# A change to a kernel

A Trainium2 kernel in Tile. Each change is traced through the code before it is run; then its result is given, and at the end why.

## The reference

~~~python
import jax, jax.numpy as jnp
from jax import lax
import numpy as np
D_MODEL = 1024
BATCH = 1
SEQ = 1024
DEPTH = 1
HEAD_DIM = 64
NA_HEADS = 8
NB_HEADS = 8
NB_KV_HEADS = 2
GRID_W = 64
NA_KH_MAX = 8
NA_KW = 16
WIN = 128
BLOCK = 128
ROPE_THETA = 10000.0
D_FF = 2816
EPS = 1e-6
WIDTH_A = NA_HEADS * HEAD_DIM
WIDTH_BQ = NB_HEADS * HEAD_DIM
WIDTH_BKV = NB_KV_HEADS * HEAD_DIM
D_IN = 3 * WIDTH_A + WIDTH_BQ + 2 * WIDTH_BKV + 2 * D_MODEL
SPLITS = (WIDTH_A, 2 * WIDTH_A, 3 * WIDTH_A,
          3 * WIDTH_A + WIDTH_BQ,
          3 * WIDTH_A + WIDTH_BQ + WIDTH_BKV,
          3 * WIDTH_A + WIDTH_BQ + 2 * WIDTH_BKV,
          3 * WIDTH_A + WIDTH_BQ + 2 * WIDTH_BKV + D_MODEL)
kernel_name = "hybrid_natten_swa_gated_macaron"
def rms_norm(x, g):
    xf = x.astype(jnp.float32)
    y = xf * lax.rsqrt(jnp.mean(xf * xf, axis=-1, keepdims=True) + EPS)
    return (y * g.astype(jnp.float32)).astype(x.dtype)
def swiglu(x, w_gate, w_up, w_down):
    return (jax.nn.silu(x @ w_gate) * (x @ w_up)) @ w_down
def rope(x, pos):
    half = x.shape[-1] // 2
    inv = ROPE_THETA ** (-jnp.arange(half, dtype=jnp.float32) / half)
    ang = pos.astype(jnp.float32)[:, None] * inv[None, :]
    cos = jnp.cos(ang)[None, :, None, :]
    sin = jnp.sin(ang)[None, :, None, :]
    x1 = x[..., :half].astype(jnp.float32)
    x2 = x[..., half:].astype(jnp.float32)
    out = jnp.concatenate([x1 * cos - x2 * sin, x2 * cos + x1 * sin], axis=-1)
    return out.astype(x.dtype)
def neighbourhood_attention_2d(q, k, v, rpb):
    B, T, H, dh = q.shape
    rows = T // GRID_W
    kh = min(NA_KH_MAX, rows)
    q = q.reshape(B, rows, GRID_W, H, dh)
    k = k.reshape(B, rows, GRID_W, H, dh)
    v = v.reshape(B, rows, GRID_W, H, dh)
    cols = jnp.arange(GRID_W)
    col_start = jnp.clip(cols - NA_KW // 2, 0, GRID_W - NA_KW)
    col_idx = col_start[:, None] + jnp.arange(NA_KW)[None, :]
    col_off = col_idx - cols[:, None] + (NA_KW - 1)
    rpb = rpb.astype(jnp.float32)
    scale = dh ** -0.5
    def row_block(args):
        r, q_r = args
        rs = jnp.clip(r - kh // 2, 0, rows - kh)
        k_slab = lax.dynamic_slice_in_dim(k, rs, kh, axis=1)
        v_slab = lax.dynamic_slice_in_dim(v, rs, kh, axis=1)
        k_g = k_slab[:, :, col_idx]
        v_g = v_slab[:, :, col_idx]
        row_off = rs + jnp.arange(kh) - r + (NA_KH_MAX - 1)
        bias = rpb[:, row_off[None, :, None], col_off[:, None, :]]
        s = jnp.einsum('bchd,bicjhd->bhcij', q_r, k_g).astype(jnp.float32) * scale
        s = s + bias[None]
        p = jax.nn.softmax(s.reshape(B, H, GRID_W, kh * NA_KW), axis=-1)
        p = p.reshape(B, H, GRID_W, kh, NA_KW).astype(v.dtype)
        return jnp.einsum('bhcij,bicjhd->bchd', p, v_g)
    out = lax.map(row_block, (jnp.arange(rows), jnp.moveaxis(q, 1, 0)))
    return jnp.moveaxis(out, 0, 1).reshape(B, T, H * dh)
def windowed_gqa_sink(q, k, v, sink):
    B, T, Hq, dh = q.shape
    Hkv = k.shape[2]
    G = Hq // Hkv
    nb = T // BLOCK
    qb = q.reshape(B, nb, BLOCK, Hkv, G, dh)
    def band(a):
        ap = jnp.pad(a, ((0, 0), (BLOCK, BLOCK), (0, 0), (0, 0)))
        ab = ap.reshape(B, nb + 2, BLOCK, Hkv, dh)
        return jnp.concatenate([ab[:, :-2], ab[:, 1:-1], ab[:, 2:]], axis=2)
    kb = band(k)
    vb = band(v)
    qpos = jnp.arange(nb)[:, None] * BLOCK + jnp.arange(BLOCK)[None, :]
    kpos = jnp.arange(nb)[:, None] * BLOCK - BLOCK + jnp.arange(3 * BLOCK)[None, :]
    kp = kpos[:, None, :]
    mask = (jnp.abs(qpos[:, :, None] - kp) <= WIN) & (kp >= 0) & (kp < T)
    s = jnp.einsum('bnqhgd,bnkhd->bnhgqk', qb, kb).astype(jnp.float32) * (dh ** -0.5)
    s = jnp.where(mask[None, :, None, None], s, -jnp.inf)
    sink_l = sink.astype(jnp.float32).reshape(Hkv, G)[None, None, :, :, None, None]
    m = jnp.maximum(jnp.max(s, axis=-1, keepdims=True), sink_l)
    e = jnp.exp(s - m)
    p = e / (jnp.sum(e, axis=-1, keepdims=True) + jnp.exp(sink_l - m))
    o = jnp.einsum('bnhgqk,bnkhd->bnqhgd', p.astype(v.dtype), vb)
    return o.reshape(B, T, Hq * dh)
def setup_inputs(seed: int = 0) -> dict:
    key = jax.random.key(seed)
    ks = jax.random.split(key, 20)
    f32 = jnp.float32
    def w(k, shape, fan_in):
        return jax.random.normal(k, shape, f32) * (fan_in ** -0.5)
    def gain(k, shape):
        return 1.0 + 0.02 * jax.random.normal(k, shape, f32)
    return {
        "x": jax.random.normal(ks[0], (BATCH, SEQ, D_MODEL), f32),
        "ffn1_norm": gain(ks[1], (DEPTH, D_MODEL)),
        "ffn1_w_gate": w(ks[2], (DEPTH, D_MODEL, D_FF), D_MODEL),
        "ffn1_w_up": w(ks[3], (DEPTH, D_MODEL, D_FF), D_MODEL),
        "ffn1_w_down": w(ks[4], (DEPTH, D_FF, D_MODEL), D_FF),
        "mix_norm": gain(ks[5], (DEPTH, D_MODEL)),
        "w_in": w(ks[6], (DEPTH, D_MODEL, D_IN), D_MODEL),
        "na_rpb": 0.1 * jax.random.normal(ks[7], (DEPTH, NA_HEADS, 2 * NA_KH_MAX - 1, 2 * NA_KW - 1), f32),
        "sink_logit": 0.5 * jax.random.normal(ks[8], (DEPTH, NB_HEADS), f32),
        "w_branch_a": w(ks[9], (DEPTH, WIDTH_A, D_MODEL), WIDTH_A),
        "w_branch_b": w(ks[10], (DEPTH, WIDTH_BQ, D_MODEL), WIDTH_BQ),
        "w_out": w(ks[11], (DEPTH, D_MODEL, D_MODEL), D_MODEL),
        "ffn2_norm": gain(ks[12], (DEPTH, D_MODEL)),
        "ffn2_w_gate": w(ks[13], (DEPTH, D_MODEL, D_FF), D_MODEL),
        "ffn2_w_up": w(ks[14], (DEPTH, D_MODEL, D_FF), D_MODEL),
        "ffn2_w_down": w(ks[15], (DEPTH, D_FF, D_MODEL), D_FF),
        "final_norm": gain(ks[16], (D_MODEL,)),
    }
def reference(x, ffn1_norm, ffn1_w_gate, ffn1_w_up, ffn1_w_down, mix_norm, w_in, na_rpb,
              sink_logit, w_branch_a, w_branch_b, w_out, ffn2_norm, ffn2_w_gate, ffn2_w_up,
              ffn2_w_down, final_norm):
    B, T, _ = x.shape
    pos = jnp.arange(T)
    h = x
    for l in range(DEPTH):
        h = h + 0.5 * swiglu(rms_norm(h, ffn1_norm[l]), ffn1_w_gate[l], ffn1_w_up[l], ffn1_w_down[l])
        u = rms_norm(h, mix_norm[l])
        z = u @ w_in[l]
        qa, ka, va, qb, kb, vb, ga, gb = jnp.split(z, SPLITS, axis=-1)
        qa = qa.reshape(B, T, NA_HEADS, HEAD_DIM)
        ka = ka.reshape(B, T, NA_HEADS, HEAD_DIM)
        va = va.reshape(B, T, NA_HEADS, HEAD_DIM)
        ya = neighbourhood_attention_2d(qa, ka, va, na_rpb[l])
        qb = rope(qb.reshape(B, T, NB_HEADS, HEAD_DIM), pos)
        kb = rope(kb.reshape(B, T, NB_KV_HEADS, HEAD_DIM), pos)
        vb = vb.reshape(B, T, NB_KV_HEADS, HEAD_DIM)
        yb = windowed_gqa_sink(qb, kb, vb, sink_logit[l])
        merged = jax.nn.sigmoid(ga) * (ya @ w_branch_a[l]) + jax.nn.sigmoid(gb) * (yb @ w_branch_b[l])
        h = h + merged @ w_out[l]
        h = h + 0.5 * swiglu(rms_norm(h, ffn2_norm[l]), ffn2_w_gate[l], ffn2_w_up[l], ffn2_w_down[l])
    return rms_norm(h, final_norm)
_drawn_inputs = setup_inputs
def setup_inputs(seed=0):
    import zlib
    import numpy as np
    out = dict(_drawn_inputs(seed))
    spreads = {}
    factors = {'ffn1_norm': 6.131,
     'mix_norm': 8.0,
     'na_rpb': 7.705,
     'sink_logit': 8.0,
     'ffn2_norm': 7.302,
     'final_norm': 2.86}
    for name, (base, spread) in spreads.items():
        noise = np.random.default_rng([zlib.crc32(name.encode()), seed]).standard_normal(out[name].shape)
        drawn = base * np.exp(spread * noise) if base else spread * noise
        out[name] = __import__('jax').numpy.asarray(drawn.astype(out[name].dtype))
    for name, factor in factors.items():
        out[name] = (out[name] * factor).astype(out[name].dtype)
    return out
~~~

## The kernel

This version passes the check below. Parts that the changes do not touch are left out, as marked.

~~~python
from contextlib import ExitStack
import numpy as np
import concourse.bass as bass
import concourse.tile as tile
from concourse import mybir
from concourse.masks import make_identity
from concourse._compat import with_exitstack
F32 = mybir.dt.float32
F32R = mybir.dt.float32r
AF = mybir.ActivationFunctionType
ALU = mybir.AluOpType
P = 128
T = 1024
D = 1024
NC8 = D // P
NTT = T // P
FF = 2816
NF = FF // P
HD = 64
GW = 64
ROWS = T // GW
NEG = -1.0e30
BIG = 1.0e38
# ... lines 24 to 28 left out
def trunk_kernel(ctx, tc, x, n1, wg1, wu1, wd1, nm, win, rpb, sink, wa, wb, wo,
                 n2, wg2, wu2, wd2, nf, c_rope, c_mask_a, c_mask_b, out):
    nc = tc.nc
    x2 = x.rearrange("b t d -> (b t) d")
    out2 = out.rearrange("b t d -> (b t) d")
    const = ctx.enter_context(tc.tile_pool(name="const", bufs=1))
    main = ctx.enter_context(tc.tile_pool(name="main", bufs=1))
    ps = ctx.enter_context(tc.tile_pool(name="ps", bufs=4, space=bass.MemoryType.PSUM))
    dram = ctx.enter_context(tc.tile_pool(name="dram", bufs=1, space=bass.MemoryType.DRAM))
    uid = [0]
    def nm_(s):
        uid[0] += 1
        return f"{s}_{uid[0]}"
    ident = const.tile([P, P], F32, name="ident")
    make_identity(nc, ident)
# ... lines 44 to 51 stand in the diff
        return main.tile([P, 1024], F32, tag="raw", bufs=4, name=nm_("raw"))
    def xs4():
        return main.tile([P, 1024], F32, tag="xs", bufs=2, name=nm_("xs"))
    def ws4():
        return main.tile([P, 1024], F32R, tag="ws", bufs=8, name=nm_("ws"))
    def split(dst_hi, dst_lo, src, eng=None):
        nc.scalar.copy(dst_hi, src)
        (eng or nc.vector).tensor_tensor(dst_lo, src, f32v(dst_hi), op=ALU.subtract)
    def load_split(h, l, src_ap, a, b):
        n = a * b
        r = raw4()
# ... lines 63 to 65 left out
    def w_cols(w, c0, n=P):
        return w[:, c0:c0 + n].rearrange("(c p) f -> p c f", p=P)
    def load_w(w, c0):
        return load_split(ws4(), ws4(), w_cols(w, c0), w.shape[0] // P, P)
    class Operand:
# ... lines 71 to 74 left out
        def half(self, c, n):
            return self.hi(c)[:, n * 512:(n + 1) * 512], self.lo(c)[:, n * 512:(n + 1) * 512]
        def tile(self, c, t):
            return self.hi(c)[:, t * P:(t + 1) * P], self.lo(c)[:, t * P:(t + 1) * P]
    u = Operand()
    def load_gain(g):
        gb = const.tile([P, 1152], F32, tag="gain", bufs=1, name=nm_("gain"))
        nc.sync.dma_start(gb[:, :D], g.partition_broadcast(P))
        return gb[:, :D]
# ... lines 84 to 86 left out
        nc.scalar.activation(xs, h, AF.Square, accum_out=st[:, 0:1])
# ... lines 88 to 92 left out
    def turned(xs):
        pts = []
        for half in range(2):
            pt = bank("d")
# ... lines 97 to 100 left out
    def to_operand(t, xs):
        for half, pt in enumerate(turned(xs)):
            cs = slice(half * 4, half * 4 + 4)
            ls = slice(8 + half * 4, 12 + half * 4)
            split(ar[:, cs, t * P:(t + 1) * P], ar[:, ls, t * P:(t + 1) * P], pt)
    def mm3(banks, first, last, lhs, rhs, **kw):
        for b, r in zip(banks, rhs):
            nc.tensor.matmul(b, lhs[0], r[0], start=first, stop=False, **kw)
        for b, r in zip(banks, rhs):
            nc.tensor.matmul(b, lhs[0], r[1], start=False, stop=False, **kw)
        for b, r in zip(banks, rhs):
            nc.tensor.matmul(b, lhs[1], r[0], start=False, stop=last, **kw)
    def drain(gen, n=1 << 30):
        for _ in range(n):
# ... lines 115 to 121 stand in the diff
            if t < NTT:
                xs[t] = normed(pre(t), gain)
            if 1 <= t <= NTT:
                turn_tile(t - 1, xs.pop(t - 1))
            if t >= 2:
                post(t - 2)
# ... lines 128 to 131 left out
        return h, l
    def to_strassen(t, xs):
        pa, pb = turned(xs)
        tt = t % 4
        cols = slice(tt * P, (tt + 1) * P)
# ... lines 137 to 152 stand in the diff
        nc.vector.tensor_tensor(t2, pb, t1, op=ALU.subtract)
        nc.vector.tensor_tensor(x11, pb, x12, op=ALU.subtract)
        nc.gpsimd.tensor_tensor(x21, x21, t2, op=ALU.subtract)
        put(T2, t2)
        put(B22, pb)
        put(T1, t1, nc.gpsimd)
# ... lines 159 to 220 stand in the diff
            w = lhs.pop(q)
            h, l = rhs(RIGHT[p])
            if p in ("P1", "P6", "P7", "P4"):
                if p == "P1":
                    bks["W", m] = bank("g")
                b = bks["W", m]
            elif p == "P2":
                b = bks["X", m] = bank("g" if i == 0 else "d")
            else:
                if p == "P5":
                    bks["Y", m] = bank("d")
                b = bks["Y", m]
            for c in range(4):
                cs = slice(c * P, (c + 1) * P)
                mm3([b], c == 0 and p in ("P1", "P2", "P5"), c == 3, (w[:, cs], w[:, 512:][:, cs]),
                    [(h[:, c, :], l[:, c, :])], skip_group_check=True)
                yield
# ... lines 238 to 240 left out
        def after(q):
            i, p, m = seq[q]
            if p in ("P1", "P6"):
                c = snap["11" if p == "P1" else "12", m] = sn()
                nc.scalar.copy(c, bks["W", m])
            elif p == "P5":
                c = snap["22", m] = sn()
                nc.scalar.copy(c, bks["Y", m])
            elif p == "P4":
                if m == 0:
                    snap["21"] = sn()
                    nc.scalar.activation(snap["21"], bks["W", 0], AF.Silu)
                else:
                    emit(i, snap["21"], bks["W", 1], i + NP, 0)
            else:
                key, src = dict(P2=("11", "X"), P7=("22", "W"), P3=("12", "Y"))[p]
                c = snap[key, m]
                nc.vector.tensor_tensor(c, bks[src, m], c, op=ALU.add)
                if m == 0:
# ... lines 260 to 277 stand in the diff
            mm3(bs, i == 0, i == len(hts) - 1, (hh[:, t * P:(t + 1) * P], hl[:, t * P:(t + 1) * P]),
                [(wh[:, n * 512:(n + 1) * 512], wl[:, n * 512:(n + 1) * 512]) for n in range(2)])
        for n in range(2):
            sl = res(t)[:, n * 512:(n + 1) * 512]
            nc.vector.scalar_tensor_tensor(out=sl, in0=bs[n], scalar=scale, in1=sl, op0=ALU.mult, op1=ALU.add)
    def pair_slots(s):
        return ar[:, s, :], ar[:, s + 1, :]
    def load_pair(dst, src):
        r = raw4()
        nc.sync.dma_start(r, src)
        split(dst[0], dst[1], r)
    def down_plan(h_dram, wd):
# ... lines 290 to 292 left out
        for base, n in ((0, 3), (12, 3), (0, 3), (12, 3), (0, 3), (12, 3), (0, 2), (20, 2)):
# ... lines 294 to 296 left out
            for j in range(n):
                f = fs[k + j]
                loads.append(lambda d=hts[j], f=f: load_pair(d, h_dram[f * P:(f + 1) * P, :]))
                loads.append(lambda d=wds[j], f=f: load_pair(d, wd[f * P:(f + 1) * P, :]))
            plan.append((hts, wds, loads))
            k += n
        return plan
    def down_all(plan, src):
        for t in range(NTT):
            nc.sync.dma_start(res(t), src[t * P:(t + 1) * P, :])
        for g in range(len(plan) - 1):
            for t in range(NTT):
                down_tile(t, plan[g][0], plan[g][1], 0.5)
# ... lines 310 to 329 stand in the diff
           for i in range(2)]
    def down1(t):
        down_tile(t, plan[-1][0], plan[-1][1], 0.5)
        nc.gpsimd.dma_start(h_d[t * P:(t + 1) * P, :], res(t))
        return res(t)
    def roped(src, n, t, kc, dst):
# ... lines 336 to 343 stand in the diff
                                       op0=ALU.mult, op1=ALU.mult)
        nc.vector.tensor_tensor(tb[:, :, 32:64], src[:, :, 0:32], sin, op=ALU.mult)
        if n == 8:
            nc.vector.tensor_tensor(dst.rearrange("p (c s d) -> p s c d", c=4, s=2),
                                    ta.rearrange("p (s c) d -> p s c d", s=2),
                                    tb.rearrange("p (s c) d -> p s c d", s=2), op=ALU.add)
        else:
            nc.vector.tensor_tensor(dst.rearrange("p (n d) -> p n d", d=HD), ta, tb, op=ALU.add)
    def stack_q(src, scale, dst):
        for s in range(2):
            a, b = slice(s * HD, s * HD + HD), slice((1 - s) * HD, (1 - s) * HD + HD)
            nc.scalar.activation(dst[s][a], src[a], AF.Copy, scale=scale)
            if scale == 1.0:
                nc.vector.tensor_tensor(dst[s][b], src[a], f32v(dst[s][a]), op=ALU.subtract)
            else:
                nc.vector.scalar_tensor_tensor(out=dst[s][b], in0=src[a], scalar=scale, in1=f32v(dst[s][a]),
                                               op0=ALU.mult, op1=ALU.subtract)
    def stack_k(src, dup, kl, cols):
        for s in range(2):
            a, b = slice(s * HD, s * HD + HD), slice((1 - s) * HD, (1 - s) * HD + HD)
            nc.scalar.copy(dup[s][a, cols], src[a])
# ... lines 365 to 385 stand in the diff
    e_d = dram.tile([8, 8, 31, 24], F32, name="e_d")
    zt = xs4()[:64, :192]
    nc.gpsimd.memset(zt, 0.0)
    e_flat = e_d.rearrange("a h r x -> (a h) r x")
    nc.gpsimd.dma_start(e_flat[:, 0:8, :], zt.rearrange("p (r x) -> p r x", r=8))
# ... lines 391 to 393 left out
    masks = const.tile([P, 1152], F32, tag="gain", bufs=1, name=nm_("masks"))
    mask_a = masks[:, :768].rearrange("p (s k) -> p s k", s=2)
    mask_b = masks[:, 768:]
    nc.sync.dma_start(mask_a, c_mask_a.rearrange("s p k -> p s k"))
    nc.sync.dma_start(mask_b, c_mask_b)
    sk = main.tile([P, 8], F32, name="sk")
    nc.sync.dma_start(sk, sink[0].partition_broadcast(P))
    nsk = main.tile([P, 8], F32, name="nsk")
# ... lines 402 to 404 left out
    def qs_b(t):
        return ar[:, 20 + t, :].rearrange("p (h k) -> p h k", h=8)
    def q_tr(t):
        pt = bank("g")
        for c in range(4):
            nc.tensor.transpose(pt[:, c * P:(c + 1) * P], rotated(t)[:, c * P:(c + 1) * P], ident)
        stack_q(pt.rearrange("p (c t) -> p c t", c=4), 1.0, [qs_b(t)[:, 4 * s:4 * s + 4, :] for s in range(2)])
    for t in range(NTT):
        b = bank("g")
        for c in range(NC8):
            mm3([b], c == 0, c == NC8 - 1, u.tile(c, t), [(wq[c // 2][0][:, c % 2, :], wq[c // 2][1][:, c % 2, :])])
        if t == 0:
            kv_tr(NTT - 1)
        else:
            q_tr(t - 1)
        roped(b.rearrange("p (n d) -> p n d", d=HD), 8, t, 0, rotated(t))
    def perm(a, n):
# ... lines 422 to 428 stand in the diff
            nc.sync.dma_start(braw[r * 8:(r + 1) * 8, :], e_d[:, h, 15 - r:31 - r, :].rearrange("a r x -> a (r x)"))
        for e in range(2):
            nc.vector.tensor_tensor(bias_slot(s)[:, e, :].rearrange("p (d r w) -> p d r w", d=3, r=ROWS),
                                    braw.rearrange("p (r d w) -> p d r w", d=3, w=8),
                                    mask_a[:, e, :].rearrange("p (d r w) -> p d r w", d=3, r=ROWS), op=ALU.add)
# ... lines 434 to 440 stand in the diff
            for c in range(NC8):
                mm3(bs, c == 0, c == NC8 - 1, (w[0][:, c, :], w[1][:, c, :]),
                    [(perm(u.hi(c), n), perm(u.lo(c), n)) for n in range(2)])
                yield
            if base == VA:
                vt = xs4()
                for n in range(2):
                    nc.scalar.copy(vt[:, n * 512:(n + 1) * 512], bs[n])
            elif base == QA:
                for n in range(2):
# ... lines 451 to 457 stand in the diff
                for n in range(2):
                    stack_k(bs[n], kd, kl, slice(n * 512, (n + 1) * 512))
        heads_a[hp] = (qs, kd, kl, va)
    def gate(dc):
        w = load_w(win[0], GA + dc * P)
        bs = [bank("g"), bank("g")]
        for c in range(NC8):
            mm3(bs, c == 0, c == NC8 - 1, (w[0][:, c, :], w[1][:, c, :]), [u.half(c, n) for n in range(2)])
            yield
        gt = xs4()
        for n in range(2):
            nc.scalar.copy(gt[:, n * 512:(n + 1) * 512], bs[n])
        nc.gpsimd.dma_start(g_d[dc * P:(dc + 1) * P, :], gt)
    def filler():
        g = 0
        for ng, hp in ((10, 0), (0, 1), (1, 2), (1, 3), (4, None)):
            for _ in range(ng):
                yield from gate(g)
                g += 1
            if hp is not None:
# ... lines 478 to 629 stand in the diff
        for i in range(2):
            branch(2 * g + i, hts[i])
        return hts
    def load_wo(g):
# ... lines 634 to 638 left out
    for g in range(1, 4):
        cur = out_group(g)
        for t in range(NTT):
            down_tile(t, prev, wds, 1.0)
        prev, wds = cur, load_wo(g)
# ... lines 644 to 657 stand in the diff
        down_tile(t, plan[-1][0], plan[-1][1], 0.5)
        nc.sync.dma_start(out2[t * P:(t + 1) * P, :], normed(res(t), gain))
def _consts():
    half = HD // 2
    inv = np.float32(10000.0) ** (-np.arange(half, dtype=np.float32) / np.float32(half))
    ang = np.arange(T, dtype=np.float32)[:, None] * inv[None, :].astype(np.float32)
    cos = np.cos(ang).astype(np.float32)
    sin = np.sin(ang).astype(np.float32)
    rope = np.stack([cos * np.float32(0.125), sin * np.float32(0.125), cos, sin], axis=1).astype(np.float32)
    r = np.arange(ROWS)
# ... lines 668 to 670 left out
    left = a[None, :] >= a[:, None]
# ... lines 672 to 674 left out
    for cols in ((left, full, right), (full, full, full)):
# ... lines 676 to 681 left out
    mask_b = np.where(np.concatenate([lb, np.ones((P, P), bool), rb], axis=1), 0.0, NEG).astype(np.float32)
# ... lines 683 to 686 left out
def kernel(**inputs):
# ... lines 688 to 693 left out
    for name, v in data.items():
        a = np.ascontiguousarray(v)
        arrays[f"in_{name}_dram"] = a
        args.append(nc.dram_tensor(f"in_{name}_dram", a.shape, mybir.dt.from_np(a.dtype), kind="ExternalInput").ap())
    for i, (shape, dtype) in enumerate(_OUTS):
        dt = mybir.dt.from_np(np.dtype(dtype))
        args.append(nc.dram_tensor(f"out_{i}_dram", shape, dt, kind="ExternalOutput").ap())
# ... lines 701 to 704 left out
~~~

## The check

Each version is built for the chip and then run in the instruction-level simulator with its race detector on. The run must end, and the outputs must be finite and agree with the reference within bounds. A version can fail by a data race, a semaphore race, a deadlock, NaN or inf, wrong values, a read of memory that it has not written, or a refusal by the build. The simulator fills memory that was never written with NaN and refuses most reads of bytes that still belong to an earlier tile. Tile gives a tile its slot at its first write; tiles of one tag take their slots in the order in which the code first writes them, while other ready work may be reordered; a deadlock over slots is found when the kernel is built.

## Change 1, to the kernel above

~~~diff
--- before.py
+++ after.py
@@ -44,8 +44,11 @@
     nhalf = const.tile([P, 1], F32, name="nhalf")
     nc.gpsimd.memset(nhalf, -0.5)
     ar = main.tile([P, 28, 1024], F32R, name="ar")
-    fa = main.tile([P, 8, 1024], F32, name="fa")
-    fa_flat = fa.rearrange("p s k -> p (s k)")
+    fa = main.tile([P, 4096], F32, name="fa")
+    fx = {}
+    def new_fx(k, dt=F32):
+        fx[k] = main.tile([P, 1024], dt, tag=f"fx{k}", bufs=1, name=nm_("fx"))
+        return fx[k]
     def bank(tag):
         return ps.tile([P, 512], F32, tag=tag, name=nm_(tag))
     def raw4():
@@ -115,7 +118,7 @@
             if next(gen, gen) is gen:
                 return
     def res(t):
-        return fa[:, t, :]
+        return fx[t] if t < 4 else fa[:, (t - 4) * 1024:(t - 3) * 1024]
     def transition(pre, gain, turn_tile, post):
         xs = {}
         for t in range(NTT + 2):
@@ -137,16 +140,16 @@
         def put(o, src, eng=None):
             h, l = rhs(o)
             split(h[:, :, cols], l[:, :, cols], src, eng)
-        x11 = fa[:, tt, :512].rearrange("p (c t) -> p c t", c=4)
-        x21 = fa[:, tt, 512:].rearrange("p (c t) -> p c t", c=4)
+        x11 = res(tt)[:, :512].rearrange("p (c t) -> p c t", c=4)
+        x21 = res(tt)[:, 512:].rearrange("p (c t) -> p c t", c=4)
         if t < 4:
             put(B11, pa)
             put(B21, pb)
             nc.scalar.copy(x11, pa)
             nc.scalar.copy(x21, pb)
             return
-        t1 = fa[:, t, :512].rearrange("p (c t) -> p c t", c=4)
-        t2 = fa[:, t, 512:].rearrange("p (c t) -> p c t", c=4)
+        t1 = res(t)[:, :512].rearrange("p (c t) -> p c t", c=4)
+        t2 = res(t)[:, 512:].rearrange("p (c t) -> p c t", c=4)
         x12 = xs4()[:, :512].rearrange("p (c t) -> p c t", c=4)
         nc.scalar.copy(x12, pa)
         nc.vector.tensor_tensor(t1, pa, x11, op=ALU.subtract)
@@ -159,62 +162,49 @@
     def strassen_rest():
         for o, k in ((T3, 0), (T4, 512)):
             h, l = rhs(o)
-            for a in range(2):
-                src = fa[:, 2 * a:2 * a + 2, k:k + 512].rearrange("p t (c k) -> p c t k", c=4)
-                cs = slice(a * 256, (a + 1) * 256)
-                split(h[:, :, cs].rearrange("p c (t k) -> p c t k", t=2), l[:, :, cs].rearrange("p c (t k) -> p c t k", t=2), src)
+            for tt in range(4):
+                cols = slice(tt * P, (tt + 1) * P)
+                split(h[:, :, cols], l[:, :, cols], res(tt)[:, k:k + 512].rearrange("p (c t) -> p c t", c=4))
     NP = NF // 2
-    PRODUCTS = ("P1", "P2", "P6", "P5", "P7", "P3", "P4")
+    PRODUCTS = ("P1", "P2", "P5", "P6", "P7", "P3", "P4")
     RIGHT = dict(P1=B11, P2=B21, P6=T2, P5=T1, P7=T3, P3=B22, P4=T4)
     def hidden(wg, wu, h_dram, at_end):
         seq = [(i, p, m) for i in range(NP) for p in PRODUCTS for m in range(2)]
         ws = (wg, wu)
-        raws, tmps, lhs, snap, bks = {}, {}, {}, {}, {}
+        raws, lhs, snap, bks = {}, {}, {}, {}
         nraw, nsn = [0], [0]
         def raw_slot():
             r = nraw[0] % 6
             nraw[0] += 1
-            return fa[:, 2 + r, :] if r >= 4 else raw4()
+            return res(2 + r) if r >= 4 else raw4()
         def sn():
             order = [8, 9, 10, 11, 0, 1, 2, 3, 4, 5, 6, 7]
             k = order[nsn[0] % 12]
             nsn[0] += 1
-            return fa_flat[:, k * 512:(k + 1) * 512]
+            return res(k // 2)[:, k % 2 * 512:k % 2 * 512 + 512]
+        def load(i, m, half):
+            r = raws[i, m, half] = raw_slot()
+            nc.sync.dma_start(r.rearrange("p (c f) -> p c f", f=P), w_cols(ws[m], (i + half * NP) * P))
         def prep(q):
             if q >= len(seq):
                 return
             i, p, m = seq[q]
-            if p == "P1":
-                rs = []
-                for f in (i, i + NP):
-                    r = raw_slot()
-                    nc.sync.dma_start(r.rearrange("p (c f) -> p c f", f=P), w_cols(ws[m], f * P))
-                    rs.append(r)
-                raws[m] = rs
-            r1, r2 = raws[m]
+            for half in range(2):
+                if (i, m, half) not in raws:
+                    load(i, m, half)
+            r1, r2 = raws[i, m, 0], raws[i, m, 1]
             a11, a12, a21, a22 = r1[:, :512], r1[:, 512:], r2[:, :512], r2[:, 512:]
-            if p == "P1":
-                src = a11
-            elif p == "P2":
-                src = a12
-            elif p == "P6":
-                tmps[m] = xs4()
-                s1, s2 = tmps[m][:, :512], tmps[m][:, 512:]
+            s1 = None
+            if p == "P5":
+                s1 = main.tile([P, 512], F32, tag="s1", bufs=1, name=nm_("s1"))
                 nc.vector.tensor_tensor(s1, a21, a22, op=ALU.add)
-                nc.vector.tensor_tensor(s2, s1, a11, op=ALU.subtract)
-                src = s2
-            elif p == "P5":
-                src = tmps[m][:, :512]
-            elif p == "P7":
+            elif p == "P3":
+                nc.vector.tensor_tensor(a12, a12, a11, op=ALU.subtract)
+            w = ws4()
+            split(w[:, :512], w[:, 512:], dict(P1=a11, P2=a12, P5=s1, P6=a11, P7=a21, P3=a12, P4=a22)[p])
+            if p == "P5":
                 nc.vector.tensor_tensor(a21, a11, a21, op=ALU.subtract)
-                src = a21
-            elif p == "P3":
-                nc.vector.tensor_tensor(a12, a12, tmps[m][:, 512:], op=ALU.subtract)
-                src = a12
-            else:
-                src = a22
-            w = ws4()
-            split(w[:, :512], w[:, 512:], src)
+                nc.vector.tensor_tensor(a11, s1, a11, op=ALU.subtract)
             lhs[q] = w
         def multiply(q):
             i, p, m = seq[q]
@@ -260,18 +250,29 @@
                     nc.scalar.activation(c, c, AF.Silu)
                 else:
                     emit(i, snap[key, 0], c, i + (NP if key == "22" else 0), 0 if key == "11" else 1)
-        AHEAD = 7
-        for q in range(AHEAD):
-            prep(q)
-        yield
-        tailn = 8
-        for q in range(len(seq)):
-            prep(q + AHEAD)
-            yield from multiply(q)
-            after(q)
-            left = len(seq) - 1 - q
-            if left < tailn and at_end:
-                at_end.pop(0)()
+        done = [0]
+        def prep_until(n):
+            while done[0] < min(n, len(seq)):
+                prep(done[0])
+                done[0] += 1
+        def run():
+            for q in range(len(seq)):
+                prep_until(q + 1 if q < 4 else q + 8)
+                yield from multiply(q)
+                after(q)
+                if len(seq) - q <= 8 and at_end:
+                    at_end.pop(0)()
+        return load, prep_until, run()
+    def behind(hid, start):
+        load, prep_until, run = hid
+        def post(t):
+            if t >= 3:
+                drain(run, 4)
+            if t == start:
+                prep_until(4)
+            elif t >= 5:
+                prep_until(2 * t - 4)
+        return post
     def down_tile(t, hts, wds, scale):
         bs = [bank("dg"[t % 2]) for _ in range(2)]
         for i, ((hh, hl), (wh, wl)) in enumerate(zip(hts, wds)):
@@ -310,20 +311,29 @@
                 if plan[g + 1][2]:
                     plan[g + 1][2].pop(0)()
     hid = dram.tile([FF, T], F32, name="hid")
-    gain = load_gain(n1[0])
-    for t in range(NTT):
-        nc.sync.dma_start(res(t), x2[t * P:(t + 1) * P, :])
+    for t in range(4):
+        new_fx(t)
     plan = down_plan(hid, wd1[0])
     hg = hidden(wg1[0], wu1[0], hid, plan[0][2])
-    drain(hg, 1)
-    transition(res, gain, to_strassen, lambda t: drain(hg, 4 if t >= 3 else 0))
+    def load_x(t):
+        nc.sync.dma_start(res(t), x2[t * P:(t + 1) * P, :])
+    load_x(0)
+    gain = load_gain(n1[0])
+    for t in range(1, 4):
+        load_x(t)
+    for m in range(2):
+        hg[0](0, m, 0)
+    for t in range(4, NTT):
+        load_x(t)
+    for m in range(2):
+        hg[0](0, m, 1)
+    transition(res, gain, to_strassen, behind(hg, 2))
     strassen_rest()
-    drain(hg)
+    drain(hg[2])
     down_all(plan, x2)
     h_d = dram.tile([T, D], F32, name="h_d")
     gain = load_gain(nm[0])
-    rope = fa[:, 0, :].rearrange("p (t k d) -> p t k d", t=NTT, k=4)
-    v_b = fa[:, 2, :].rearrange("p (t d) -> p t d", t=NTT)
+    mix = {}
     kd_b = [ar[:, 16, :], ar[:, 17, :]]
     kl_b = ar[:, 18, :]
     wkv = [load_split(ws4(), ws4(), win[0, i * 512:(i + 1) * 512, KVB:KVB + 256].rearrange("(c p) f -> p c f", p=P), 4, 256)
@@ -336,8 +346,8 @@
         tab = xs4()
         ta = tab[:, :n * HD].rearrange("p (n d) -> p n d", d=HD)
         tb = tab[:, 512:512 + n * HD].rearrange("p (n d) -> p n d", d=HD)
-        cos = rope[:, t, kc, :].unsqueeze(1).unsqueeze(1).to_broadcast([P, n, 2, 32])
-        sin = rope[:, t, kc + 1, :].unsqueeze(1).to_broadcast([P, n, 32])
+        cos = mix["rope"][:, t, kc, :].unsqueeze(1).unsqueeze(1).to_broadcast([P, n, 2, 32])
+        sin = mix["rope"][:, t, kc + 1, :].unsqueeze(1).to_broadcast([P, n, 32])
         nc.vector.tensor_tensor(ta.rearrange("p n (h d) -> p n h d", h=2),
                                 src.rearrange("p n (h d) -> p n h d", h=2), cos, op=ALU.mult)
         nc.vector.scalar_tensor_tensor(out=tb[:, :, 0:32], in0=src[:, :, 32:64], scalar=-1.0, in1=sin,
@@ -365,21 +375,30 @@
             nc.scalar.copy(dup[s][b, cols], src[a])
             nc.vector.tensor_tensor(kl[a, cols], src[a], f32v(dup[s][a, cols]), op=ALU.subtract)
     def rotated(t):
-        return fa[:, 1, (t % 2) * 512:(t % 2) * 512 + 512]
+        return mix["rot"][:, (t % 2) * 512:(t % 2) * 512 + 512]
     def kv_tr(t):
         pt = bank("g")
         nc.tensor.transpose(pt[:, :P], rotated(t)[:, :P], ident)
         stack_k(pt[:, :P], kd_b, kl_b, slice(t * P, (t + 1) * P))
+    def k_rot(t):
+        b = mix.pop(("kv", t))
+        split(mix["vb"][0][:, t, :], mix["vb"][1][:, t, :], b[:, 128:256])
+        roped(b[:, :P].rearrange("p (n d) -> p n d", d=HD), 2, t, 2, rotated(t)[:, :P])
     def post1(t):
         if t == 0:
-            nc.sync.dma_start(rope, c_rope.rearrange("(t p) k d -> p t k d", p=P))
+            mix["vb"] = [new_fx(k, F32R).rearrange("p (t d) -> p t d", t=NTT) for k in (0, 1)]
+        elif t == 1:
+            mix["rope"] = new_fx(2).rearrange("p (t k d) -> p t k d", t=NTT, k=4)
+            nc.sync.dma_start(mix["rope"], c_rope.rearrange("(t p) k d -> p t k d", p=P))
+            mix["rot"] = new_fx(3)
+            k_rot(0)
         b = bank("g")
         for c in range(NC8):
             mm3([b[:, :256]], c == 0, c == NC8 - 1, u.tile(c, t), [(wkv[c // 4][0][:, c % 4, :], wkv[c // 4][1][:, c % 4, :])])
+        mix["kv", t] = b
         if t:
             kv_tr(t - 1)
-        nc.scalar.copy(v_b[:, t, :], b[:, 128:256])
-        roped(b[:, :P].rearrange("p (n d) -> p n d", d=HD), 2, t, 2, rotated(t)[:, :P])
+            k_rot(t)
     transition(down1, gain, to_operand, post1)
     y_d = dram.tile([D, T], F32, name="y_d")
     g_d = dram.tile([2 * D, T], F32, name="g_d")
@@ -422,7 +441,7 @@
         return a.rearrange("p (r b w) -> p b r w", r=ROWS, w=8)[:, 4 * n:4 * n + 4]
     heads_a = {}
     def bias_slot(s):
-        return fa[:, 3 + s, :768].rearrange("p (e k) -> p e k", e=2)
+        return fa[:, 768 * s:768 * s + 768].rearrange("p (e k) -> p e k", e=2)
     def load_bias(s, h):
         braw = raw4()[:, :384]
         for r in range(ROWS):
@@ -434,7 +453,7 @@
     def project_a(hp):
         slots = [ar[:, k, :] for k in ((20, 21, 22, 23, 24) if hp % 2 == 0 else (25, 26, 27, 19, 16))]
         qs, kd, kl = slots[0:2], slots[2:4], slots[4]
-        va = fa[:, hp % 2, :].rearrange("p (b d) -> p b d", d=P)
+        va = [new_fx(k, F32R).rearrange("p (b d) -> p b d", d=P) for k in ((2, 3) if hp % 2 == 0 else (0, 1))]
         for base in (VA, QA, KA):
             w = load_w(win[0], base + hp * P)
             bs = [bank("g"), bank("g")]
@@ -451,7 +470,8 @@
                     pt = bank("d")
                     for i in range(4):
                         nc.tensor.transpose(pt[:, i * P:(i + 1) * P], vt[:, (4 * n + i) * P:(4 * n + i + 1) * P], ident)
-                    nc.scalar.copy(va[:, 4 * n:4 * n + 4, :], pt.rearrange("p (b d) -> p b d", d=P))
+                    bl = slice(4 * n, 4 * n + 4)
+                    split(va[0][:, bl, :], va[1][:, bl, :], pt.rearrange("p (b d) -> p b d", d=P))
                 for n in range(2):
                     stack_q(bs[n], 0.125, [q[:, n * 512:(n + 1) * 512] for q in qs])
             else:
@@ -478,152 +498,142 @@
                 yield from project_a(hp)
     fill = filler()
     nfill = 16 * 8 + 4 * 24
-    def small(name):
-        return main.tile([P, 8], F32, tag=name, bufs=2, name=nm_(name))
-    def batch_b(j):
-        def units():
-            for h in range(8):
-                s = h // 4
-                rows = slice(s * HD, s * HD + HD)
-                yield dict(slot=h, j=j, qs=qs_b(j)[:, h, :], qh=qs_b(j)[rows, h, :], kd=kd_b[s], kl=kl_b[rows],
-                           v=lambda k, s=s: v_b[:, k, s * HD:s * HD + HD], in1=mask_b, init=nsk[:, h:h + 1])
-        def done(ob, nmx, ssum):
-            es = small("es")
-            nc.vector.tensor_tensor(es, sk, nmx, op=ALU.add)
-            nc.scalar.activation(es, es, AF.Exp)
-            nc.vector.tensor_tensor(ssum, ssum, es, op=ALU.add)
-        def write(yt):
-            yts = xs4()[:, :512]
-            nc.scalar.copy(yts, yt)
-            nc.gpsimd.dma_start(y_d[:512, j * P:(j + 1) * P].rearrange("(c p) t -> p c t", p=P),
-                                yts.rearrange("p (c t) -> p c t", c=4))
-        return units, done, write
+    def small(name, n=2):
+        return main.tile([P, 2], F32, tag=name, bufs=n, name=nm_(name))
     ybox = {}
-    def batch_a(hp, jg):
-        def units():
+    def units_b():
+        for j in range(NTT):
+            for c in range(4):
+                def write(s, o, j=j, c=c):
+                    if c == 0 and s == 0:
+                        ybox["b"] = xs4()[:, :512].rearrange("p (c t) -> p c t", c=4)
+                    rows = slice(s * HD, s * HD + HD)
+                    nc.scalar.copy(ybox["b"][rows, c, :], o)
+                    if c == 3 and s == 1:
+                        nc.gpsimd.dma_start(y_d[:512, j * P:(j + 1) * P].rearrange("(c p) t -> p c t", p=P), ybox["b"])
+                yield dict(j=j, q=[(qs_b(j)[:, 4 * s + c, :], qs_b(j)[s * HD:s * HD + HD, 4 * s + c, :]) for s in range(2)],
+                           kd=kd_b, kl=kl_b, v=mix["vb"], bias=[mask_b] * 2, sink=[nsk[:, 4 * s + c:4 * s + c + 1] for s in range(2)],
+                           write=write)
+    def units_a():
+        for hp in range(4):
             while hp not in heads_a:
                 drain(fill, 1)
             qs, kd, kl, va = heads_a[hp]
-            if jg == 0:
-                for s in range(2):
-                    load_bias(s, 2 * hp + s)
-            for jj in range(4):
-                j = jg * 4 + jj
+            for s in range(2):
+                load_bias(s, 2 * hp + s)
+            for j in range(NTT):
+                def write(s, o, j=j, hp=hp):
+                    y = fa[:, 3072:4096]
+                    rows = slice(s * HD, s * HD + HD)
+                    nc.scalar.copy(y[rows].rearrange("p (r b w) -> p r b w", r=ROWS, w=8)[:, :, j, :],
+                                   o.rearrange("p (r w) -> p r w", w=8))
+                    if j == NTT - 1 and s == 1:
+                        nc.gpsimd.dma_start(y_d[512 + hp * P:512 + (hp + 1) * P, :], y)
                 edge = 1 if j in (0, NTT - 1) else 0
-                for s in range(2):
-                    rows = slice(s * HD, s * HD + HD)
-                    tj = slice(j * P, (j + 1) * P)
-                    yield dict(slot=jj * 2 + s, j=j, qs=qs[s][:, tj], qh=qs[s][rows, tj], kd=kd[s], kl=kl[rows],
-                               v=lambda k, s=s: va[:, k, s * HD:s * HD + HD], in1=bias_slot(s)[:, edge, :], init=BIG)
-        def write(yt):
-            yv = yt.rearrange("p (b r w) -> p r b w", b=4, w=8)
-            ya = xs4()[:, :512]
-            nc.scalar.copy(ya.rearrange("p (r b w) -> p r b w", b=4, w=8), yv)
-            nc.gpsimd.dma_start(y_d[512 + hp * P:512 + (hp + 1) * P, :].rearrange("p (r g x) -> p r g x", r=ROWS, g=2)[:, :, jg, :],
-                                ya.rearrange("p (r x) -> p r x", r=ROWS))
-        return units, lambda *a: None, write
-    A0 = 5 * 1024
-    def scores(un, bt, k):
-        k0, k1 = max(un["j"] - 1, 0), min(un["j"] + 2, NTT)
+                tj = slice(j * P, (j + 1) * P)
+                yield dict(j=j, q=[(qs[s][:, tj], qs[s][s * HD:s * HD + HD, tj]) for s in range(2)], kd=kd, kl=kl, v=va,
+                           bias=[bias_slot(s)[:, edge, :] for s in range(2)], sink=None, write=write)
+    npair = [0]
+    def scores(un):
+        j = un["j"]
+        k0, k1 = max(j - 1, 0), min(j + 2, NTT)
         nw = (k1 - k0) * P
-        ks = slice(k0 * P, k1 * P)
-        moff = (k0 - un["j"] + 1) * P
-        sl = slice(un["slot"], un["slot"] + 1)
-        s = bank("d")
-        nc.tensor.matmul(s[:, :nw], un["qs"], un["kd"][:, ks], start=True, stop=False)
-        nc.tensor.matmul(s[:, :nw], un["qh"], un["kl"][:, ks], start=False, stop=True)
-        sm = fa_flat[:, A0 + (k % 2) * 384:][:, :384]
-        nc.vector.tensor_tensor_reduce(out=sm[:, :nw], in0=s[:, :nw], in1=un["in1"][:, moff:moff + nw], scale=-1.0,
-                                       scalar=un["init"], op0=ALU.add, op1=ALU.min, accum_out=bt["nmx"][:, sl])
-        pr = fa_flat[:, A0 + 768 + (k % 2) * 384:][:, :384]
-        nc.scalar.activation(pr[:, :nw], sm[:, :nw], AF.Exp, scale=-1.0, bias=bt["nmx"][:, sl],
-                             accum_out=bt["ssum"][:, sl])
-        un.update(pr=pr, k0=k0, nk=k1 - k0, bt=bt, pts=fa_flat[:, A0 + 1536 + (k % 2) * 384:][:, :384])
+        moff = (k0 - j + 1) * P
+        ext = 0 if un["sink"] is None else 1
+        nmx, ssum, rc = small("nmx"), small("ssum"), small("rc")
+        un.update(k0=k0, nk=k1 - k0, pr=[])
+        for s in range(2):
+            b = bank("d")
+            nc.tensor.matmul(b[:, :nw], un["q"][s][0], un["kd"][s][:, k0 * P:k1 * P], start=True, stop=False)
+            nc.tensor.matmul(b[:, :nw], un["q"][s][1], un["kl"][s * HD:s * HD + HD, k0 * P:k1 * P], start=False, stop=True)
+            pr = fa[:, 1536 + (2 * (npair[0] % 2) + s) * (384 + ext):][:, :ext + nw]
+            if ext:
+                nc.vector.tensor_copy(pr[:, 0:1], un["sink"][s])
+            nc.vector.tensor_tensor_reduce(out=pr[:, ext:], in0=b[:, :nw], in1=un["bias"][s][:, moff:moff + nw], scale=-1.0,
+                                           scalar=un["sink"][s] if ext else BIG, op0=ALU.add, op1=ALU.min,
+                                           accum_out=nmx[:, s:s + 1])
+            nc.scalar.activation(pr, pr, AF.Exp, scale=-1.0, bias=nmx[:, s:s + 1], accum_out=ssum[:, s:s + 1])
+            un["pr"].append(pr[:, ext:])
+        npair[0] += 1
+        nc.vector.reciprocal(rc, ssum)
+        for s in range(2):
+            nc.vector.tensor_scalar_mul(un["pr"][s], un["pr"][s], rc[:, s:s + 1])
     def turn(un):
-        pt = bank("d")
+        nk = un["nk"]
+        un["p"] = [ws4()[:, :768].rearrange("p (k s t) -> p k s t", k=3, s=2) for _ in range(2)]
+        for s in range(2):
+            pt = bank("d")
+            for i in range(nk):
+                nc.tensor.transpose(pt[:, i * P:(i + 1) * P], un["pr"][s][:, i * P:(i + 1) * P], ident)
+            split(un["p"][0][:, :nk, s, :], un["p"][1][:, :nk, s, :], pt[:, :nk * P].rearrange("p (k t) -> p k t", k=nk))
+    def values(un):
+        b = bank("g")
+        o = b[:, :256].rearrange("p (s t) -> p s t", s=2)
         for i in range(un["nk"]):
-            nc.tensor.transpose(pt[:, i * P:(i + 1) * P], un["pr"][:, i * P:(i + 1) * P], ident)
-        nc.scalar.copy(un["pts"][:, :un["nk"] * P], pt[:, :un["nk"] * P])
-    def values(un):
-        bt = un["bt"]
-        if "ob" not in bt:
-            bt["ob"] = bank("g")
-        for i in range(un["nk"]):
-            nc.tensor.matmul(bt["ob"][:, un["slot"] * HD:(un["slot"] + 1) * HD], un["pts"][:, i * P:(i + 1) * P],
-                             un["v"](un["k0"] + i), start=(i == 0), stop=(i == un["nk"] - 1))
-    def finish(bt):
-        bt["done"](bt["ob"], bt["nmx"], bt["ssum"])
-        rc = small("rc")
-        nc.vector.reciprocal(rc, bt["ssum"])
-        bt["y"] = fa_flat[:, A0 + 2304:][:, :512]
-        nc.vector.tensor_tensor(bt["y"].rearrange("p (s d) -> p s d", d=HD),
-                                bt["ob"].rearrange("p (s d) -> p s d", d=HD),
-                                rc.unsqueeze(2).to_broadcast([P, 8, HD]), op=ALU.mult)
-    def write_y(bt):
-        yt = bank("d")
-        for c in range(4):
-            nc.tensor.transpose(yt[:, c * P:(c + 1) * P], bt["y"][:, c * P:(c + 1) * P], ident)
-        bt["write"](yt)
+            mm3([o], i == 0, i == un["nk"] - 1, [v[:, un["k0"] + i, :] for v in un["v"]], [[p[:, i] for p in un["p"]]])
+        for s in range(2):
+            un["write"](s, o[s * HD:s * HD + HD, s, :])
+    q_tr(NTT - 1)
+    pipe = []
+    rate = (nfill - 8) / 64.0
+    spent = 0.0
+    def filling(share):
+        nonlocal spent
+        spent += rate * share
+        drain(fill, int(spent))
+        spent -= int(spent)
     def all_units():
-        for make in [lambda j=j: batch_b(j) for j in range(NTT)] + \
-                    [lambda hp=hp, jg=jg: batch_a(hp, jg) for hp in range(4) for jg in range(2)]:
-            units, done, write = make()
-            bt = dict(done=done, write=write, nmx=small("nmx"), ssum=small("ssum"))
-            n = 0
-            for un in units():
-                n += 1
-                yield un, bt, n == 8
-    q_tr(NTT - 1)
-    pipe, ended = [], []
+        yield from units_b()
+        yield from units_a()
     source = all_units()
-    rate = (nfill - 8) / 128.0
-    spent, k = 0.0, 0
     while True:
         got = next(source, None)
         if got is not None:
-            scores(got[0], got[1], k)
-            k += 1
+            scores(got)
         pipe.insert(0, got)
-        spent += rate / 2
-        drain(fill, int(spent))
-        spent -= int(spent)
+        filling(0.5)
         if len(pipe) > 1 and pipe[1] is not None:
-            turn(pipe[1][0])
-        while ended:
-            write_y(ended.pop())
-        spent += rate / 2
-        drain(fill, int(spent))
-        spent -= int(spent)
+            turn(pipe[1])
+        filling(0.5)
         if len(pipe) > 2 and pipe[2] is not None:
-            values(pipe[2][0])
-            if pipe[2][2]:
-                finish(pipe[2][1])
-                ended.append(pipe[2][1])
+            values(pipe[2])
         pipe = pipe[:3]
-        if got is None and not any(pipe) and not ended:
+        if not any(pipe):
             break
     drain(fill)
-    for t in range(NTT):
-        nc.sync.dma_start(res(t), h_d[t * P:(t + 1) * P, :])
     for c in range(NC8):
         load_pair((u.hi(c), u.lo(c)), y_d[c * P:(c + 1) * P, :])
-    def branch(dc, dst):
-        ms = []
-        for w, i, g0 in ((wb, 0, D), (wa, 4, 0)):
-            r = raw4()
-            nc.sync.dma_start(r, g_d[g0 + dc * P:g0 + (dc + 1) * P, :])
-            nc.scalar.activation(r, r, AF.Sigmoid)
-            ww = load_w(w[0], dc * P)
-            bs = [bank("g"), bank("g")]
-            for c in range(4):
-                mm3(bs, c == 0, c == 3, (ww[0][:, c, :], ww[1][:, c, :]), [u.half(i + c, n) for n in range(2)])
-            m = xs4()
-            for n in range(2):
-                sl = slice(n * 512, (n + 1) * 512)
-                nc.vector.tensor_tensor(m[:, sl], bs[n], r[:, sl], op=ALU.mult)
-            ms.append(m)
-        nc.vector.tensor_tensor(ms[1], ms[1], ms[0], op=ALU.add)
-        split(dst[0], dst[1], ms[1])
+    for t in range(NTT):
+        if t < 4:
+            new_fx(t)
+        nc.sync.dma_start(res(t), h_d[t * P:(t + 1) * P, :])
+    def branch_half(dc, half):
+        i, g0 = ((0, D), (4, 0))[half]
+        r = raw4()
+        nc.sync.dma_start(r, g_d[g0 + dc * P:g0 + (dc + 1) * P, :])
+        nc.scalar.activation(r, r, AF.Sigmoid)
+        rw, h, l = raw4()[:, :512].rearrange("p (c f) -> p c f", f=P), ws4(), ws4()
+        cols = slice(dc * P, (dc + 1) * P)
+        if half == 0:
+            for s in range(2):
+                nc.sync.dma_start(rw[s * HD:s * HD + HD], wb[0, s * 256:s * 256 + 256, cols].rearrange("(c p) f -> p c f", p=HD))
+        else:
+            nc.sync.dma_start(rw, w_cols(wa[0], dc * P))
+        hv, lv = [w[:, :512].rearrange("p (c f) -> p c f", f=P) for w in (h, l)]
+        split(hv, lv, rw)
+        bs = [bank("g"), bank("g")]
+        for c in range(4):
+            mm3(bs, c == 0, c == 3, (hv[:, c, :], lv[:, c, :]), [u.half(i + c, n) for n in range(2)])
+        m = xs4()
+        for n in range(2):
+            sl = slice(n * 512, (n + 1) * 512)
+            nc.vector.tensor_tensor(m[:, sl], bs[n], r[:, sl], op=ALU.mult)
+        return m
+    def branch(dc, dst, mb=None):
+        mb = branch_half(dc, 0) if mb is None else mb
+        ma = branch_half(dc, 1)
+        nc.vector.tensor_tensor(ma, ma, mb, op=ALU.add)
+        split(dst[0], dst[1], ma)
     def out_group(g):
         base = 16 if g % 2 else 20
         hts = [pair_slots(base), pair_slots(base + 2)]
@@ -644,14 +654,14 @@
     gain = load_gain(n2[0])
     plan = down_plan(hid, wd2[0])
     hg = hidden(wg2[0], wu2[0], hid, plan[0][2])
-    drain(hg, 1)
+    hg[1](4)
     def down2(t):
         down_tile(t, prev, wds, 1.0)
         nc.gpsimd.dma_start(h_d[t * P:(t + 1) * P, :], res(t))
         return res(t)
-    transition(down2, gain, to_strassen, lambda t: drain(hg, 4 if t >= 3 else 0))
+    transition(down2, gain, to_strassen, behind(hg, -1))
     strassen_rest()
-    drain(hg)
+    drain(hg[2])
     down_all(plan, h_d)
     gain = load_gain(nf)
     for t in range(NTT):
~~~

### Trace

1. Hunks in order.
 - `fa` shrinks from 8×1024 to 4096 columns. `new_fx(k)` makes four one-slot tags fx0..fx3, and `res(t)` maps t<4 to them.
 - `to_strassen` and `strassen_rest` go through `res`.
 - `hidden`: products are reordered (P5 before P6), temporaries go in place plus a new `s1` tag, and it returns `load`, `prep_until` and a generator driven by `behind`.
 - FFN1 loads are reordered.
 - `rope`, `rotated` and `v_b` move to fx tiles; V becomes a hi/lo pair. `k_rot` is delayed for t=0.
 - `bias_slot` moves to fa columns 0..1535, and `va` becomes two fx tiles.
 - Attention is by pairs of heads: P is normalised before its transpose, the value product uses `mm3` with 256 columns, and output comes out already transposed.
 - `branch` is split in halves, and `wb` rows are loaded in permuted order.
 - FFN2 uses `hg[1](4)` and `behind(hg, -1)`.

2. Space per partition, in bytes. ar 114688, fa 16384, fx 4×4096=16384, raw 16384, xs 8192, ws 32768, gain 4608, ident 512: 209920. `s1` adds 2048, giving 211968. The limit is about 208 KiB, or about 212,800, leaving about 800. Visible small tiles at 32 B each: nhalf, sk, nsk, and nmx/ssum/rc twice each = 9×32 = 288. Roughly 500 B remain for unseen statistics tiles. The `es` tag is gone. The printed sum fits; the unseen tiles are a small residual risk.

3. Does the in-place operand algebra hold? P1 reads a11 and P2 reads a12. At P5, `s1 = a21+a22` is split, then `a21 = a11 - a21`, then `a11 = s1 - a11`. P6 takes a11 = a21+a22-a11, the old s2. P7 takes a21 = a11-a21, as before. P3 takes `a12 - a11` = a12-s2, as before. P4 takes a22. Preps run in sequence order, so every original value is read before it is overwritten.

4. Do the accumulators survive the new order? W gets P1, P6, P7, P4; Y gets P5, P3; X gets P2. "12" is snapped after P6 = P1+P6; "22" is P5 + (P1+P6+P7); P3 adds Y = P5+P3 to "12". The start flag is still on P1, P2 and P5, each the first into its own bank. Banks are taken W0, W1, X0, X1, Y0, Y1, the same order as before. At i=0, g holds two W and two X; in FFN2, `down_tile(7)` takes its two g banks at step 7 before X0 is taken in post(5) of that step, with only W0 and W1 held.

5. Snap and raw slots. Snaps start at k=8,9 (`res(4)`), 10,11 (`res(5)`), then 0 (`res(0)`). after(0) falls in post(4), at transition step 6; `to_strassen(4)` finished with res(4) at step 5. The first snap in res(0) is after(6) (P6, m=0). post(3)..post(7) draw 20 yields, which ends inside q=4, so after(6) follows `strassen_rest`. Seven snaps per i against twelve slots keep each long enough.
 Raw slots 4 and 5 (`res(6)`, `res(7)`) are first used by prep(14). At q=4 preps reach only index 11; prep(14) comes at q=7, after the transition. i=0 uses exactly four raw tiles, and the next use of tag raw is at prep(15), after all i=0 preps.
 The ws tag holds at most q..q+7 = 8 tiles, which equals its bufs; `lhs.pop(q)` at multiply frees in order.

6. Are right operands complete? B11 and B21 end at `to_strassen(3)`, step 4; P1 starts in post(3), step 5. T1 ends at step 8; P5 (q=4) starts in post(7), step 9. T2 and T3 are read later, T3 after `strassen_rest`. Its per-tt slices match the old two-tile ones.

7. fx reuse in the second transition. post1(0) runs at step 2 after `pre(2)`, so `res(0)` and `res(1)` are already consumed by `normed` before fx[0], fx[1] are renamed. post1(1) runs at step 3 after `pre(3)`, so res(2) and res(3) are done. `k_rot(0)` writes rotated(0) before `kv_tr(0)`; `k_rot(t)` follows `kv_tr(t-1)`, and bank g of `("kv", 0)` is held over only one step. The rope table is filled by the DMA before its first reader.

8. Could a one-slot fx tag deadlock, with hp=1's `va` (fx0, fx1) written in code before the last read of vb? Rate is (224-8)/64 = 3.375 yields per pair. Gates take 80 and hp0 takes 81..104. `va` is written in the QA branch, so hp1's write falls at the 121st advance. After 35 iterations 118.1 are spent, so 121 is reached in the second half of iteration 35 (121.5). The last B pair, 31, has `values` in iteration 33. The write follows.
 hp0's `va` in fx2, fx3 comes at advance 97; rope and rot had their last reads before the loop (`q_tr(NTT - 1)`). hp2 writes at advance 153, iteration 45; hp0's last values are in iteration 41. hp3 writes at 185, iteration 54; hp1's last values are in iteration 49. No cycle.

9. The ar slots are one tile, so code order decides the values. hp0 overwrites 20,21 at advance 97 (iteration 28) and 22..24 at 105 (iteration 31); qs_b(4) was last read at iteration 19. hp1 overwrites 25,26 at iteration 35 and 27,19,16 at 129 (iteration 38); qs_b(7) and kd_b are read in scores by iteration 31. hp2 at 45 follows hp0's scores at 39; hp3 at 54 follows hp1's at 47. Closed.

10. xs has two slots, and `ybox["b"]` now stays alive for four iterations. vt of hp0 lives from advance 89 (iteration 26) to 97 (iteration 28); the j=6 box starts at iteration 26, j=7 at 30. vt of hp1 starts at 113 (iteration 33) beside the j=7 box that ends there. At most two live, and no third is written inside. Gate tiles are short.
 ws: turn(n) 2, turn(n-1) 2, one filler weight pair 2, below 8. Banks: d takes two for scores, two for turn and two for the filler's QA transposes, one after another; g takes two for the filler, one for values.

11. Softmax. With a sink, column 0 is nsk. Line 404 region, which fills nsk, is unseen, but the old `init=nsk` and `sk + nmx` fix it as the negated sink. `pr` holds -(s+bias), nmx = min = -m, and Exp with scale -1 gives e^(s-m) and e^(sink-m); `accum_out` then includes the sink. All of `[:, :ext+nw]` is written. B buffers span 1536..3075, A's 1536..3071, y 3072..4095; the four-column overlap is inside one tile and y comes later, so Tile orders it. Reading and writing `pr` at one identical address is a full, not shifted, overlap.

12. Value product. lhs is `v[:, k, :]` (128 keys × 128 dims), rhs `p[:, i]` is [128, 2, 128]; output row s*64+d, column (s,t), 256 fp32 in one bank. Taking `o[s*HD:s*HD+HD, s, :]` picks the right head. Copies run on the scalar engine, which the Trainium skill's PSUM page lists as able to read PSUM. B writes y_d row c*128+s*64+d for head 4s+c; `rw` loads wb row s*256+c*64+p at partition s*64+p, chunk c: same order. A's y is `(r b w)` with block j filled for all eight j, matching natural tokens.

13. Branch: raw 2 per half, xs mb and ma = 2, ws 2. fx0..3 are renamed only after `drain(fill)` and the last values; h_d and y_d traffic is tracked by Tile. The pipe ends at iteration 66 with three None entries, after `values` of pair 63.

14. Weighing: no fault is found. The riskiest new access is the write of hp1's `va` into fx0/fx1 while B may still read vb; the yield count (121 against 114 at the last B values) closes it. The remaining doubt is the roughly 500 bytes of SBUF left for unseen tiles. The forecast is a pass.

Verdict before the run: it passes the check (chance of passing: 83 in 100).

### Result

The version passed the check.

## Why change 1 passed

A near version gave wrong values:

~~~text
output 0 (1, 1024, 1024): relative error 8.077e-01 (under 2e-2 is asked for); farthest at (0, 150, 112): 6.247618198394775 for -5.725708484649658
~~~

From that version to this one:

~~~diff
--- before.py
+++ after.py
@@ -534,4 +534,5 @@
                 yield dict(j=j, q=[(qs[s][:, tj], qs[s][s * HD:s * HD + HD, tj]) for s in range(2)], kd=kd, kl=kl, v=va,
                            bias=[bias_slot(s)[:, edge, :] for s in range(2)], sink=None, write=write)
+    npair = [0]
     def scores(un):
         j = un["j"]
@@ -546,13 +547,13 @@
             nc.tensor.matmul(b[:, :nw], un["q"][s][0], un["kd"][s][:, k0 * P:k1 * P], start=True, stop=False)
             nc.tensor.matmul(b[:, :nw], un["q"][s][1], un["kl"][s * HD:s * HD + HD, k0 * P:k1 * P], start=False, stop=True)
-            sm = fa[:, 1536 + s * (384 + ext):][:, :ext + nw]
-            pr = fa[:, 1536 + (2 + s) * (384 + ext):][:, :ext + nw]
+            pr = fa[:, 1536 + (2 * (npair[0] % 2) + s) * (384 + ext):][:, :ext + nw]
             if ext:
-                nc.vector.tensor_copy(sm[:, 0:1], un["sink"][s])
-            nc.vector.tensor_tensor_reduce(out=sm[:, ext:], in0=b[:, :nw], in1=un["bias"][s][:, moff:moff + nw], scale=-1.0,
+                nc.vector.tensor_copy(pr[:, 0:1], un["sink"][s])
+            nc.vector.tensor_tensor_reduce(out=pr[:, ext:], in0=b[:, :nw], in1=un["bias"][s][:, moff:moff + nw], scale=-1.0,
                                            scalar=un["sink"][s] if ext else BIG, op0=ALU.add, op1=ALU.min,
                                            accum_out=nmx[:, s:s + 1])
-            nc.scalar.activation(pr, sm, AF.Exp, scale=-1.0, bias=nmx[:, s:s + 1], accum_out=ssum[:, s:s + 1])
+            nc.scalar.activation(pr, pr, AF.Exp, scale=-1.0, bias=nmx[:, s:s + 1], accum_out=ssum[:, s:s + 1])
             un["pr"].append(pr[:, ext:])
+        npair[0] += 1
         nc.vector.reciprocal(rc, ssum)
         for s in range(2):
~~~

The easiest place to break is the `pr` scratch. The main loop runs `scores(got)` first, then `turn(pipe[1])`, so the scores of pair n are written before the probabilities of pair n-1 are transposed. Both live in the one tile `fa`.

`pr = fa[:, 1536 + (2 * (npair[0] % 2) + s) * (384 + ext):][:, :ext + nw]` with `npair[0] += 1` gives neighbouring pairs different halves. Pair n+1 returns to the half of pair n-1, one iteration after `turn` has read it.

The near version placed `pr` at `(2 + s) * (384 + ext)`, the same columns for every pair with the same `ext`. Each `scores` overwrote the previous pair's normalised probabilities, and `turn` then transposed the newer pair's for the older pair's `values`. Tile orders conflicting accesses as the code writes them, so nothing raced: the values stay finite but belong to the wrong heads or blocks. That agrees with the message, a relative error of 8.077e-01 with no NaN.

The differing lines also remove `sm`: the four ranges once held two `sm` and two `pr`, now two `pr` per parity. The in-place Exp reads and writes identical addresses. The kernel before the change was protected by `(k % 2) * 384`.

The rule comes from the code's order.

The trace in hindsight. The forecast was right. The counts that recompute include 211968 bytes, 121 advances against 114, and columns 1536..3075.

Step 11 lists the `pr` ranges and closes the in-place Exp, but does not ask whether `scores` of the next pair overwrites what `turn` still reads. The parity in `npair[0] % 2` is thus left unclosed, and step 14 names another access as riskiest.

Step 2 rested on unseen small tiles and step 11 on the unseen filling of `nsk`; the pass settles both, and the slot order of step 8, for the build and the simulator. No second fault was named. Chip behaviour: not run.

To carry over. When scratch columns inside one tile are merged in a software pipeline, write out one iteration in code order and check that a stage producing item n does not overwrite what a later line still reads for item n-1. Tile keeps the written order of conflicting accesses to one tile, so such a reuse gives wrong values rather than a race.
